# Weight-stream loading on the sync engine: first ring of chunks issued between the input tiles, next layer's first ring issued at the end of each layer, flat padded stream in DRAM

A Trainium2 kernel in raw Bass, reviewed for correctness before it was run.

## The reference

~~~python
import jax
import jax.numpy as jnp
from jax import lax
import numpy as np
D_MODEL = 1024
BATCH = 1
SEQ = 512
DEPTH = 2
D_MIX = D_MODEL
RET_HEADS = 8
RET_DK = 64
RET_DV = 64
RET_CHUNK = 128
ROPE_BASE = 10000.0
NSA_HEADS = 8
NSA_KV_HEADS = 2
NSA_GROUP = NSA_HEADS // NSA_KV_HEADS
NSA_DH = 64
CMP_BLOCK = 32
CMP_STRIDE = 16
CMP_HIDDEN = 4 * NSA_DH
SLC_BLOCK = 64
SLC_TOPN = 16
WINDOW = 512
Q_BLOCK = 128
D_FF = 2816
CONV_WIDTH = 3
RMS_EPS = 1e-6
SEL_FORCE = 1e3
NEG_INF = -1e30
IN_SPLITS = (RET_HEADS * RET_DK, RET_HEADS * RET_DK, RET_HEADS * RET_DV, RET_HEADS * RET_DV, NSA_HEADS * NSA_DH, 6 * NSA_KV_HEADS * NSA_DH, 3 * NSA_HEADS)
IN_COLS = 2 * RET_HEADS * RET_DK + 2 * RET_HEADS * RET_DV + NSA_HEADS * NSA_DH + 6 * NSA_KV_HEADS * NSA_DH + 3 * NSA_HEADS
kernel_name = 'hybrid_retnet_nsa_convffn_sandwich'
def rms_norm(x, g):
    xf = x.astype(jnp.float32)
    y = xf * lax.rsqrt(jnp.mean(xf * xf, axis=-1, keepdims=True) + RMS_EPS)
    return (y * g.astype(jnp.float32)).astype(x.dtype)
def masked_softmax(s, mask):
    s = jnp.where(mask, s.astype(jnp.float32), NEG_INF)
    m = jnp.max(s, axis=-1, keepdims=True)
    e = jnp.where(mask, jnp.exp(s - m), 0.0)
    return e / jnp.maximum(jnp.sum(e, axis=-1, keepdims=True), 1e-30)
def rotary(x, pos):
    half = x.shape[-1] // 2
    inv = 1.0 / (ROPE_BASE ** jnp.linspace(0.0, 1.0, half, dtype=jnp.float32))
    ang = pos.astype(jnp.float32)[:, None] * inv[None, :]
    cos = jnp.cos(ang)[:, None, :].astype(x.dtype)
    sin = jnp.sin(ang)[:, None, :].astype(x.dtype)
    x1, x2 = x[..., :half], x[..., half:]
    return jnp.concatenate([x1 * cos - x2 * sin, x1 * sin + x2 * cos], axis=-1)
def retention(q, k, v, g):
    B, T, _ = q.shape
    H, C = RET_HEADS, RET_CHUNK
    N = T // C
    pos = jnp.arange(T)
    q = rotary(q.reshape(B, T, H, RET_DK), pos)
    k = rotary(k.reshape(B, T, H, RET_DK), pos) * (RET_DK ** -0.5)
    v = v.reshape(B, T, H, RET_DV)
    to_chunks = lambda a: a.reshape(B, N, C, H, a.shape[-1]).transpose(0, 3, 1, 2, 4)
    q, k, v = to_chunks(q), to_chunks(k), to_chunks(v)
    log_g = jnp.log(1.0 - 2.0 ** (-5.0 - jnp.arange(H, dtype=jnp.float32)))
    i = jnp.arange(C, dtype=jnp.float32)
    diff = i[:, None] - i[None, :]
    dmask = jnp.where(diff >= 0, jnp.exp(jnp.maximum(diff, 0.0)[None] * log_g[:, None, None]), 0.0).astype(q.dtype)
    zeta = jnp.exp((C - 1 - i)[None, :] * log_g[:, None]).astype(q.dtype)
    xi = jnp.exp((i + 1)[None, :] * log_g[:, None]).astype(q.dtype)
    chunk_decay = jnp.exp(C * log_g).astype(q.dtype)
    scores = jnp.einsum('bhncd,bhnsd->bhncs', q, k) * dmask[None, :, None]
    o_inner = jnp.einsum('bhncs,bhnse->bhnce', scores, v)
    kv = jnp.einsum('bhncd,bhnce->bhnde', k, v * zeta[None, :, None, :, None])
    def step(state, kv_n):
        return chunk_decay[None, :, None, None] * state + kv_n, state
    _, states = lax.scan(step, jnp.zeros_like(kv[:, :, 0]), jnp.moveaxis(kv, 2, 0))
    states = jnp.moveaxis(states, 0, 2)
    o_cross = jnp.einsum('bhncd,bhnde->bhnce', q * xi[None, :, None, :, None], states)
    o = (o_inner + o_cross).astype(jnp.float32)
    o = o * lax.rsqrt(jnp.mean(o * o, axis=-1, keepdims=True) + RMS_EPS)
    o = o.transpose(0, 2, 3, 1, 4).reshape(B, T, H * RET_DV).astype(g.dtype)
    return jax.nn.silu(g) * o
def compress(k, pos_emb, w1, b1, w2, b2):
    T = k.shape[2]
    nc = (T - CMP_BLOCK) // CMP_STRIDE + 1
    idx = jnp.arange(nc)[:, None] * CMP_STRIDE + jnp.arange(CMP_BLOCK)[None, :]
    blk = k[:, :, idx, :] + pos_emb
    z = blk.reshape(blk.shape[0], blk.shape[1], nc, CMP_BLOCK * NSA_DH)
    return jax.nn.gelu(z @ w1 + b1) @ w2 + b2
def nsa(nq, nkv, ngate, kpos, kw1, kb1, kw2, kb2, vpos, vw1, vb1, vw2, vb2):
    B, T, _ = nq.shape
    Hk, G, dh = NSA_KV_HEADS, NSA_GROUP, NSA_DH
    q = nq.reshape(B, T, Hk, G, dh).transpose(0, 2, 3, 1, 4)
    kv = nkv.reshape(B, T, 6, Hk, dh).transpose(2, 0, 3, 1, 4)
    gates = jax.nn.sigmoid(ngate.astype(jnp.float32)).reshape(B, T, Hk, G, 3).astype(nq.dtype)
    kc = compress(kv[0], kpos, kw1, kb1, kw2, kb2)
    vc = compress(kv[1], vpos, vw1, vb1, vw2, vb2)
    nc = kc.shape[2]
    ns = T // SLC_BLOCK
    n_sel = min(SLC_TOPN, ns)
    ks_blk = kv[2].reshape(B, Hk, ns, SLC_BLOCK, dh)
    vs_blk = kv[3].reshape(B, Hk, ns, SLC_BLOCK, dh)
    kw_p = jnp.pad(kv[4], ((0, 0), (0, 0), (WINDOW, 0), (0, 0)))
    vw_p = jnp.pad(kv[5], ((0, 0), (0, 0), (WINDOW, 0), (0, 0)))
    ci = jnp.arange(nc)
    sj = jnp.arange(ns)
    c_start = ci * CMP_STRIDE
    overlap = ((c_start[:, None] < (sj[None, :] + 1) * SLC_BLOCK) & (c_start[:, None] + CMP_BLOCK > sj[None, :] * SLC_BLOCK)).astype(jnp.float32)
    bi = jnp.arange(B)[:, None, None, None]
    hi = jnp.arange(Hk)[None, :, None, None]
    scale = dh ** -0.5
    nb = T // Q_BLOCK
    def block(b):
        s0 = b * Q_BLOCK
        t = s0 + jnp.arange(Q_BLOCK)
        qb = lax.dynamic_slice_in_dim(q, s0, Q_BLOCK, axis=3) * scale
        gb = lax.dynamic_slice_in_dim(gates, s0, Q_BLOCK, axis=1).transpose(0, 2, 3, 1, 4)
        sc = jnp.einsum('bhgqd,bhcd->bhgqc', qb, kc)
        mc = (c_start + CMP_BLOCK - 1)[None, :] <= t[:, None]
        pc = masked_softmax(sc, mc)
        o_cmp = jnp.einsum('bhgqc,bhcd->bhgqd', pc.astype(vc.dtype), vc)
        imp = jnp.einsum('bhqc,cs->bhqs', jnp.sum(pc, axis=2), overlap)
        cur = t // SLC_BLOCK
        forced = (sj[None, :] == 0) | (sj[None, :] == cur[:, None]) | (sj[None, :] == cur[:, None] - 1)
        causal_blk = sj[None, :] * SLC_BLOCK <= t[:, None]
        score = jnp.where(causal_blk, imp + jnp.where(forced, SEL_FORCE, 0.0), NEG_INF)
        _, sel = lax.top_k(score, n_sel)
        kg = ks_blk[bi, hi, sel]
        vg = vs_blk[bi, hi, sel]
        ss = jnp.einsum('bhgqd,bhqnkd->bhgqnk', qb, kg).reshape(B, Hk, G, Q_BLOCK, n_sel * SLC_BLOCK)
        pos_s = (sel[..., None] * SLC_BLOCK + jnp.arange(SLC_BLOCK)).reshape(B, Hk, 1, Q_BLOCK, n_sel * SLC_BLOCK)
        ps = masked_softmax(ss, pos_s <= t[:, None]).reshape(B, Hk, G, Q_BLOCK, n_sel, SLC_BLOCK)
        o_slc = jnp.einsum('bhgqnk,bhqnkd->bhgqd', ps.astype(vg.dtype), vg)
        kwb = lax.dynamic_slice_in_dim(kw_p, s0, Q_BLOCK + WINDOW, axis=2)
        vwb = lax.dynamic_slice_in_dim(vw_p, s0, Q_BLOCK + WINDOW, axis=2)
        pw = s0 - WINDOW + jnp.arange(Q_BLOCK + WINDOW)
        mw = (pw[None, :] <= t[:, None]) & (pw[None, :] > t[:, None] - WINDOW) & (pw[None, :] >= 0)
        pwin = masked_softmax(jnp.einsum('bhgqd,bhkd->bhgqk', qb, kwb), mw)
        o_win = jnp.einsum('bhgqk,bhkd->bhgqd', pwin.astype(vwb.dtype), vwb)
        return gb[..., 0:1] * o_cmp + gb[..., 1:2] * o_slc + gb[..., 2:3] * o_win
    o = lax.map(block, jnp.arange(nb))
    return o.transpose(1, 0, 4, 2, 3, 5).reshape(B, T, NSA_HEADS * dh)
def conv_ffn(h, w_up, conv_w, conv_b, w_down):
    u = h @ w_up
    u = lax.conv_general_dilated(u, conv_w[:, None, :], (1,), [(CONV_WIDTH - 1, 0)], dimension_numbers=('NWC', 'WIO', 'NWC'), feature_group_count=u.shape[-1]) + conv_b
    a, v = jnp.split(u, 2, axis=-1)
    return (jax.nn.gelu(a) * v) @ w_down
def setup_inputs(seed: int = 0) -> dict:
    key = jax.random.key(seed)
    ks = jax.random.split(key, 24)
    nrm = lambda k, shape, s: jax.random.normal(k, shape, jnp.float32) * s
    gain = lambda k: 1.0 + 0.05 * jax.random.normal(k, (DEPTH, D_MODEL), jnp.float32)
    L = CMP_BLOCK * NSA_DH
    return {
        'x': nrm(ks[0], (BATCH, SEQ, D_MODEL), 1.0),
        'ln_mix_pre': gain(ks[1]),
        'ln_mix_post': gain(ks[2]),
        'ln_ffn_pre': gain(ks[3]),
        'ln_ffn_post': gain(ks[4]),
        'w_in': nrm(ks[5], (DEPTH, D_MODEL, IN_COLS), D_MODEL ** -0.5),
        'w_out': nrm(ks[6], (DEPTH, D_MIX, D_MODEL), D_MIX ** -0.5),
        'cmp_k_pos': nrm(ks[7], (DEPTH, CMP_BLOCK, NSA_DH), 0.1),
        'cmp_k_w1': nrm(ks[8], (DEPTH, L, CMP_HIDDEN), L ** -0.5),
        'cmp_k_b1': nrm(ks[9], (DEPTH, CMP_HIDDEN), 0.01),
        'cmp_k_w2': nrm(ks[10], (DEPTH, CMP_HIDDEN, NSA_DH), CMP_HIDDEN ** -0.5),
        'cmp_k_b2': nrm(ks[11], (DEPTH, NSA_DH), 0.01),
        'cmp_v_pos': nrm(ks[12], (DEPTH, CMP_BLOCK, NSA_DH), 0.1),
        'cmp_v_w1': nrm(ks[13], (DEPTH, L, CMP_HIDDEN), L ** -0.5),
        'cmp_v_b1': nrm(ks[14], (DEPTH, CMP_HIDDEN), 0.01),
        'cmp_v_w2': nrm(ks[15], (DEPTH, CMP_HIDDEN, NSA_DH), CMP_HIDDEN ** -0.5),
        'cmp_v_b2': nrm(ks[16], (DEPTH, NSA_DH), 0.01),
        'ffn_w_up': nrm(ks[17], (DEPTH, D_MODEL, 2 * D_FF), D_MODEL ** -0.5),
        'ffn_conv_w': nrm(ks[18], (DEPTH, CONV_WIDTH, 2 * D_FF), CONV_WIDTH ** -0.5),
        'ffn_conv_b': nrm(ks[19], (DEPTH, 2 * D_FF), 0.01),
        'ffn_w_down': nrm(ks[20], (DEPTH, D_FF, D_MODEL), D_FF ** -0.5),
    }
def reference(x, ln_mix_pre, ln_mix_post, ln_ffn_pre, ln_ffn_post, w_in, w_out, cmp_k_pos, cmp_k_w1, cmp_k_b1, cmp_k_w2, cmp_k_b2, cmp_v_pos, cmp_v_w1, cmp_v_b1, cmp_v_w2, cmp_v_b2, ffn_w_up, ffn_conv_w, ffn_conv_b, ffn_w_down):
    bounds = np.cumsum(IN_SPLITS)[:-1].tolist()
    for l in range(DEPTH):
        h = rms_norm(x, ln_mix_pre[l])
        proj = h @ w_in[l]
        rq, rk, rv, rg, nq, nkv, ngate = jnp.split(proj, bounds, axis=-1)
        y_ret = retention(rq, rk, rv, rg)
        y_nsa = nsa(nq, nkv, ngate, cmp_k_pos[l], cmp_k_w1[l], cmp_k_b1[l], cmp_k_w2[l], cmp_k_b2[l], cmp_v_pos[l], cmp_v_w1[l], cmp_v_b1[l], cmp_v_w2[l], cmp_v_b2[l])
        mix = jnp.concatenate([y_ret, y_nsa], axis=-1) @ w_out[l]
        x = x + rms_norm(mix, ln_mix_post[l])
        h = rms_norm(x, ln_ffn_pre[l])
        f = conv_ffn(h, ffn_w_up[l], ffn_conv_w[l], ffn_conv_b[l], ffn_w_down[l])
        x = x + rms_norm(f, ln_ffn_post[l])
    return x
_drawn_inputs = setup_inputs
def setup_inputs(seed=0):
    import zlib
    import numpy as np
    out = dict(_drawn_inputs(seed))
    spreads = {}
    factors = {'cmp_k_pos': 6.716,
     'cmp_k_b1': 64.0,
     'cmp_k_b2': 64.0,
     'cmp_v_b1': 8.0,
     'cmp_v_b2': 4.471,
     'ffn_conv_b': 4.197}
    for name, (base, spread) in spreads.items():
        noise = np.random.default_rng([zlib.crc32(name.encode()), seed]).standard_normal(out[name].shape)
        drawn = base * np.exp(spread * noise) if base else spread * noise
        out[name] = jnp.asarray(drawn.astype(out[name].dtype))
    for name, factor in factors.items():
        out[name] = (out[name] * factor).astype(out[name].dtype)
    return out
~~~

## The kernel before

This version passed the check below.

Parts that the change does not touch are left out, as marked.

~~~python
from contextlib import ExitStack
import numpy as np
import concourse.bass as bass
from concourse import mybir
F32 = mybir.dt.float32
F32R = mybir.dt.float32r
BF16 = mybir.dt.bfloat16
ACT = mybir.ActivationFunctionType
ALU = mybir.AluOpType
AXX = mybir.AxisListType.X
P = 128
DEPTH, SEQ, D = 2, 512, 1024
T = SEQ // P
KD = D // P
RH, DK = 8, 64
NH, NKV, DH = 8, 2, 64
G = NH // NKV
CB, CS = 32, 16
NC = (SEQ - CB) // CS + 1
NCP = 32
HID = 4 * DH
FF = 2816
KF = FF // P
EPS = 1e-6
NEG = -1e30
NEG_GUARD = -1e29
SM = DH ** -0.5
EB = 3
SB = 8
CW = 1024
RING = 4
C_T = 0
C_TV = C_T + 16
NTV = 2 * NKV * DH + 3 * NH
# ... lines 35 to 39 left out
C_WO = C_F2 + 6
C_UP = C_WO + 8
C_DN = C_UP + 2 * KF
NCH = C_DN + KF
O_COS, O_SIN, O_NSIN = 0, 128, 256
O_DM = 384
O_XI = O_DM + RH * P
O_ZE = O_XI + 4 * P
O_BD = O_ZE + RH
O_DE = O_BD + P
O_ID = O_DE + 4
O_CA = O_ID + P
O_CM = O_CA + P
O_II = O_CM + T * NCP
NCONST = O_II + P // 2
Q_POS = 0
# ... lines 56 to 58 left out
Q_CV = Q_B2K + 2
NPAR = Q_CV + 2 * KF * 4
MIDDLE = [("turn", 0), ("chunk", C_F0), ("score", 0), ("chunk", C_F1), ("out", 0), ("turn", 1),
# ... lines 62 to 65 left out
RET_NORM_AFTER = {C_W1K + 1: 0, C_W1V + 1: 1, C_W1V + 3: 2, C_F2 + 1: 3}
def build(nc, x_in, wstream, gains, pars, b2v_in, consts, x_out):
    ctx = ExitStack()
    with ctx:
        def sb(name, shape, dt=F32, stack=ctx):
            return stack.enter_context(nc.sbuf_tensor(name, shape, dt))
        sems = {}
        def sem(name, per_layer, start=0):
            s = ctx.enter_context(nc.semaphore(name))
            sems[name] = (s, per_layer, start)
            return s
        def upto(s, layer, count):
            per, start = next((n, f) for q, n, f in sems.values() if q is s)
            assert count + start > 0, s
            return layer * per + (count + start)
        const = sb("const", [P, NCONST])
        ident_b = sb("ident_b", [P, P], BF16)
# ... lines 83 to 86 left out
        act_lo = sb("act_lo", [P, KD, SEQ], F32R)
        raw = sb("raw", [P, RING, CW])
        w_hi = sb("w_hi", [P, RING, CW], F32R)
        w_lo = sb("w_lo", [P, RING, CW], F32R)
        g_mix_pre = sb("g_mix_pre", [P, D])
        g_rest = sb("g_rest", [P, 3, D])
# ... lines 93 to 112 left out
        VS = sb("VS", [P, T, 2 * NKV, 2 * DH], F32R)
# ... lines 114 to 141 left out
        with ExitStack() as att:
            pt_h = sb("pt_h", [P, 2, G * P], F32R, att)
            pt_l = sb("pt_l", [P, 2, G * P], F32R, att)
            E = sb("E", [P, EB, G, SEQ], F32, att)
            QS = sb("QS", [P, NH, SEQ], F32R, att)
            KH = sb("KH", [P, 2 * NKV, SEQ], F32R, att)
            KL = sb("KL", [P, 2 * NKV, SEQ], F32R, att)
# ... lines 149 to 156 left out
        bank = ctx.enter_context(nc.psum_tensor("bank", [P, 8, 512], F32))
# ... lines 158 to 168 left out
        AHEAD = 8
        raw_loaded = [sem(f"raw_loaded{s}", 16 * len(range(s, NCH, RING))) for s in range(RING)]
        hi_ready = sem("hi_ready", NCH)
        lo_ready = sem("lo_ready", NCH, start=RING)
        w_used = sem("w_used", NCH, start=RING)
        x_loaded = [sem(f"x_loaded{t}", 0) for t in range(T)]
        masks_loaded = sem("masks_loaded", 0)
        tables_loaded = sem("tables_loaded", 0)
# ... lines 177 to 231 left out
        NU = T * NKV * 2
        JOBS = []
# ... lines 234 to 243 left out
        NI = T * NKV + 2 * NKV * T * (T + 1) // 2
# ... lines 245 to 261 left out
        Y_BANK = (5, 3, 4, 5)
        KC_AT = HID + 2 * NKV * NCP
        ff_hi = lambda k: g_hi[:, k, :] if k < 2 else act_hi[:, (k - 2) % KD, :]
        ff_lo = lambda k: g_lo[:, k, :] if k < 2 else act_lo[:, (k - 2) % KD, :]
        WO_CHUNK_AT = {NI - 8: C_WO + 2, NI - 5: C_WO + 3}
        Q_BANK = (4, 5, 3, 4)
        EARLY_JOBS = {1: (0, 1), 2: (2, 3, 4), 3: (5, 6, 7)}
        UNITS = [(i, g, b) for i in reversed(range(T)) for g in range(NKV) for b in range(2)]
        query_tile = lambda v: (T - 1 - v // NKV, v % NKV)
        ITEMS = []
        UNIT_ITEMS = []
        for n, (i, g, b) in enumerate(UNITS):
            at = len(ITEMS)
            ITEMS += [(n, n // 2, j) for j in range(i + 1)]
            if b == 1:
                ITEMS.append((None, n // 2, 0))
            UNIT_ITEMS.append(range(at, len(ITEMS)))
        assert len(ITEMS) == NI
        FIRST_OF_V = {v: min(k for k, it in enumerate(ITEMS) if it[1] == v) for v in range(T * NKV)}
        LAST_OF_V = {v: max(k for k, it in enumerate(ITEMS) if it[1] == v) for v in range(T * NKV)}
# ... lines 282 to 285 left out
            if room < width or 2 * width > SEQ:
                slot, room, after = (slot + 1) % EB, SEQ, last_user.get((slot + 1) % EB)
            E_AT.append((slot, SEQ - room))
            E_AFTER.append(after)
            room -= width
            last_user[slot] = n
        SCORES_AT = {}
        for z, (n, r, count) in enumerate(JOBS):
            if n >= 2:
                before = UNIT_ITEMS[n - 2]
                at = before[0] + r * len(before) // G
                if count > 1:
                    at = 0
                SCORES_AT[z] = max(at, SCORES_AT.get(z - 1, -1) + (1 if count > 1 else 0),
                                   SCORES_AT.get(z - 2, -1) + 1,
                                   last_turn(E_AFTER[n]) if E_AFTER[n] is not None else 0)
                assert SCORES_AT[z] + 2 <= UNIT_ITEMS[n][0]
        jobs_at = lambda k: [z for z, at in SCORES_AT.items() if at == k]
        pairs_at = lambda k: [(JOBS[z][0], p) for z in jobs_at(k) for p in range(2)
                              if JOBS[z][1] < 2 * p + 2 <= JOBS[z][1] + JOBS[z][2]]
        RS_PRE1 = lambda t: 2 * t
        RS_RET = lambda n: 8 + 2 * n
        RS_POST2 = lambda t: 36 + 3 * t
        SQ_PRE1 = lambda t: t
        SQ_POST2 = lambda t: 16 + 2 * t
        MID_NORMS = [("post", 0), ("pre", 0), ("post", 1), ("post", 2), ("pre", 1), ("pre", 2), ("post", 3), ("pre", 3)]
        ACT_MID = [("post", 0), ("pre", 0), ("post", 1), ("post", 2), ("pre", 1), ("halves", 0), ("pre", 2),
                   ("chunks", 3), ("post", 3), ("halves", 1), ("halves", 2), ("pre", 3), ("halves", 3)]
        DVE_MID = [("post", 0), ("pre", 0), ("post", 1), ("post", 2), ("pre", 1), ("halves", 0), ("pre", 2),
                   ("halves", 1), ("halves", 2), ("post", 3), ("pre", 3), ("halves", 3)]
        RS_MID, SQ_MID, rs, sq = {}, {}, 16, 4
        for what in MID_NORMS:
            RS_MID[what], SQ_MID[what] = rs, sq
            rs, sq = (rs + 3, sq + 2) if what[0] == "post" else (rs + 2, sq + 1)
        def slot_free(eng, s, layer, c):
            before = c - RING if c >= RING else max(range(c, NCH, RING)) - NCH
            eng.wait_ge(s, layer * NCH + (before + 1 + RING))
        def chunk_used(eng, layer, c):
            eng.wait_ge(w_used, layer * NCH + (c + 1 + RING))
        def tile_done(eng, layer, done, block_no, t, last_chunk):
            if t < T - 1:
                eng.wait_ge(done, upto(done, layer, (T - 1) * block_no + t + 1))
            else:
                chunk_used(eng, layer, last_chunk)
        block = ctx.enter_context(nc.Block())
        @block.sync
        def _(sp):
            sp.dma_start(x[:, 0, :], x_in[0:P, :]).then_inc(x_loaded[0], 16)
            sp.dma_start(g_mix_pre[:], gains[0, 0:1, 0:D].broadcast_to([P, D])).then_inc(mixpre_loaded, 16)
            sp.dma_start(const[:, O_ID:NCONST], consts[:, O_ID:NCONST]).then_inc(masks_loaded, 16)
            for t in range(1, T):
                sp.dma_start(x[:, t, :], x_in[t * P:(t + 1) * P, :]).then_inc(x_loaded[t], 16)
            sp.dma_start(const[:, 0:O_ID], consts[:, 0:O_ID]).then_inc(tables_loaded, 16)
            def load(layer, c, s, quad=None):
                if quad is None:
                    slot_free(sp, lo_ready, layer, c)
                    sp.dma_start(raw[:, s, :], wstream[layer, c]).then_inc(raw_loaded[s], 16)
                else:
                    sp.wait_ge(lo_ready, layer * NCH + quad * RING + (s + 1))
                    sp.dma_start(raw[:, s, :], wstream[layer, quad * RING + s]).then_inc(raw_loaded[s], 16)
            with sp.Fori(0, DEPTH) as l:
                for c in range(RING):
                    load(l, c, c)
                sp.wait_ge(x_step, upto(x_step, l, 0))
                sp.dma_start(par[:], pars[l]).then_inc(par_loaded, 16)
                sp.dma_start(b2v[:], b2v_in[l, 0:1, :].broadcast_to([NCP, DH])).then_inc(par_loaded, 16)
                sp.dma_start(g_rest[:].rearrange("p a d -> p (a d)"),
                             gains[l, 1:2, :].broadcast_to([P, 3 * D])).then_inc(par_loaded, 16)
                with sp.Fori(1, C_UP // RING) as quad:
                    for s in range(RING):
                        load(l, None, s, quad)
                sp.wait_ge(h_ready, upto(h_ready, l, 4))
                sp.dma_start(g_mix_pre[:], gains[l + 1, 0:1, 0:D].broadcast_to([P, D]))\
                    .then_inc(mixpre_loaded, 16)
                with sp.Fori(C_UP // RING, NCH // RING) as quad:
                    for s in range(RING):
                        load(l, None, s, quad)
                for c in range(NCH // RING * RING, NCH):
                    load(l, c, c % RING)
            for t in range(T):
                sp.wait_ge(x_step, upto(x_step, DEPTH - 1, 12 + 3 * (t + 1)))
                sp.dma_start(x_out[t * P:(t + 1) * P, :], x[:, t, :]).then_inc(stored, 16)
            sp.wait_ge(stored, 16 * T)
            sp.wait_ge(mixpre_loaded, 16 * (DEPTH + 1))
        @block.gpsimd
        def _(pool):
            pool.sem_inc(lo_ready, RING)
            pool.sem_inc(rstd_step, 1)
            nc.gpsimd.memset(minus_half[:], -0.5).then_inc(half_set, 1)
            nc.gpsimd.memset(eps1[:], EPS).then_inc(half_set, 1)
            nc.gpsimd.memset(eps4[:], 4.0 * EPS).then_inc(half_set, 1)
            nc.gpsimd.memset(minus_one[:], -1.0).then_inc(half_set, 1)
            pool.wait_ge(half_set, 4)
            def split_lo(layer, c):
                s = c % RING
                pool.wait_ge(hi_ready, upto(hi_ready, layer, c + 1))
                slot_free(pool, w_used, layer, c)
                nc.gpsimd.tensor_tensor(w_lo[:, s, :], raw[:, s, :], r32(w_hi[:, s, :]), ALU.subtract)\
                    .then_inc(lo_ready, 1)
            def split_lo_quad(layer, quad):
                for s in range(RING):
                    pool.wait_ge(hi_ready, layer * NCH + quad * RING + (s + 1))
                    pool.wait_ge(w_used, layer * NCH + quad * RING + (s + 1))
                    nc.gpsimd.tensor_tensor(w_lo[:, s, :], raw[:, s, :], r32(w_hi[:, s, :]),
                                            ALU.subtract).then_inc(lo_ready, 1)
            def inv_root(layer, step, source, eps, with_eps, out):
                nc.gpsimd.tensor_tensor(with_eps, source, eps, ALU.add).then_inc(rstd_step, 1)
                pool.wait_ge(rstd_step, upto(rstd_step, layer, step + 1))
                nc.gpsimd.tensor_tensor(out, with_eps, minus_half[:, 0:out.shape[-1]], ALU.pow)\
                    .then_inc(rstd_step, 1)
            def inv_root_pre(layer, step, sq, col):
                pool.wait_ge(sq_done, upto(sq_done, layer, sq + 1))
                inv_root(layer, step, sq_sum[:, sq:sq + 1], eps1[:], mean_eps[:, col:col + 1], rstd[:, col:col + 1])
            def inv_root_post(layer, step, sq, col):
                pool.wait_ge(sq_done, upto(sq_done, layer, sq + 2))
                nc.gpsimd.tensor_tensor(mean[:, col:col + 1], sq_sum[:, sq:sq + 1], sq_sum[:, sq + 1:sq + 2],
                                        ALU.add).then_inc(rstd_step, 1)
                pool.wait_ge(rstd_step, upto(rstd_step, layer, step + 1))
                inv_root(layer, step + 1, mean[:, col:col + 1], eps1[:], mean_eps[:, col:col + 1],
                         rstd[:, col:col + 1])
            with pool.Fori(0, DEPTH) as l:
                for t in range(T):
                    inv_root_pre(l, RS_PRE1(t), SQ_PRE1(t), 4 * t)
                    split_lo(l, t)
                with pool.Fori(1, C_F0 // RING) as quad:
                    split_lo_quad(l, quad)
                for c in range(C_F0, C_F2 + 4):
                    split_lo(l, c)
                    if c in RET_NORM_AFTER:
                        n = RET_NORM_AFTER[c]
                        pool.wait_ge(head_sum, upto(head_sum, l, n + 1))
                        if n:
                            pool.wait_ge(y_step, upto(y_step, l, 2 * n - 1))
                            pool.wait_ge(rstd_step, upto(rstd_step, l, RS_RET(n)))
# ... lines 420 to 436 left out
                def out_rest(v):
                    i, g = query_tile(v)
                    dst = (slice(None), slice(4 + 2 * g, 6 + 2 * g), slice(i * P, (i + 1) * P))
                    pool.wait_ge(oh_done, upto(oh_done, l, v + 1))
                    nc.gpsimd.tensor_tensor(act_lo[dst], o_f[:], r32(act_hi[dst]), ALU.subtract).then_inc(ol_done, 1)
# ... lines 442 to 453 left out
                for what, t in MID_NORMS:
# ... lines 455 to 457 left out
                    if what == "post":
                        inv_root_post(l, RS_MID[what, t], SQ_MID[what, t], 4 * t + 1)
                    else:
                        inv_root_pre(l, RS_MID[what, t], SQ_MID[what, t], 4 * t + 2)
                for c in range(C_UP + 2, C_UP + RING):
                    split_lo(l, c)
                with pool.Fori(C_UP // RING + 1, NCH // RING) as quad:
                    split_lo_quad(l, quad)
                for c in range(NCH // RING * RING, NCH):
                    split_lo(l, c)
                for t in range(T):
                    inv_root_post(l, RS_POST2(t), SQ_POST2(t), 4 * t + 3)
        @block.scalar
        def _(act):
            def hi(layer, c):
                s = c % RING
                act.wait_ge(raw_loaded[s], upto(raw_loaded[s], layer, 16 * (c // RING + 1)))
                slot_free(act, w_used, layer, c)
                nc.scalar.activation(w_hi[:, s, :], raw[:, s, :], ACT.Copy).then_inc(hi_ready, 1)
            def hi_quad(layer, quad, s):
                act.wait_ge(raw_loaded[s], layer * sems[f"raw_loaded{s}"][1] + quad * 16 + 16)
                act.wait_ge(w_used, layer * NCH + quad * RING + (s + 1))
                nc.scalar.activation(w_hi[:, s, :], raw[:, s, :], ACT.Copy).then_inc(hi_ready, 1)
            def square_pre(layer, t, sq):
                act.wait_ge(sq_done, upto(sq_done, layer, sq))
# ... lines 483 to 495 left out
            act.sem_inc(sq_done, 1)
            with act.Fori(0, DEPTH) as l:
                for t in range(T):
                    act.wait_ge(x_loaded[t], 16)
                    act.wait_ge(x_step, upto(x_step, l, 3 * (t + 1) - 12))
                    square_pre(l, t, SQ_PRE1(t))
# ... lines 502 to 581 left out
                def exps(z):
# ... lines 583 to 585 left out
                    act.wait_ge(m_step, upto(m_step, l, 2 * z + 2))
                    if E_AFTER[n] is not None:
                        act.wait_ge(pt_done, upto(pt_done, l, last_turn(E_AFTER[n]) + 1))
                    if n >= SB:
# ... lines 590 to 613 left out
                def p_round(k):
                    rows = NCP if ITEMS[k][0] is None else P
                    act.wait_ge(pt_done, upto(pt_done, l, k + 1))
                    if k >= 2:
# ... lines 618 to 646 left out
                for what, t in ACT_MID:
# ... lines 648 to 653 left out
                    elif what == "pre":
                        act.wait_ge(x_step, upto(x_step, l, 3 * t + 3))
                        square_pre(l, t, SQ_MID[what, t])
                    else:
                        act_halves(l, 4 + t, t)
                hi(l, C_UP + 3)
                def conv_first(it, p, s):
                    act.wait_ge(w_used, l * NCH + it * RING + (C_UP + 2 * p + s + 1 + RING))
                    act.wait_ge(g_ready, l * KF + it * 2 + 1)
                    col = it * 2 + (s * KF + p)
# ... lines 664 to 685 left out
                for k in range(2, KF):
                    act.wait_ge(w_used, upto(w_used, l, C_DN + max(k - 1 - KD, 0)))
                    ff_round(k)
                    if C_DN + k + RING - 3 < NCH and k >= 3:
                        hi(l, C_DN + k + RING - 3)
                for t in range(T):
                    tile_done(act, l, dn_done, 0, t, NCH - 1)
                    square_post(l, t, SQ_POST2(t))
        @block.vector
        def _(dve):
            def minus(out, a, b):
                return nc.vector.tensor_tensor(out, a, b, ALU.subtract)
            def normalise(layer, n, t, gain, rs, col):
                if n % 4 >= 2:
# ... lines 700 to 727 left out
            with dve.Fori(0, DEPTH) as l:
# ... lines 729 to 769 left out
                def turned(n):
# ... lines 771 to 775 left out
                    if n < T - 1:
                        if n:
                            dve.wait_ge(kv_done, upto(kv_done, l, n))
                        else:
                            dve.wait_ge(rv_ready, upto(rv_ready, l, 4))
                        nc.vector.tensor_tensor(vz[:].rearrange("p (h e) -> p h e", h=RH),
# ... lines 782 to 792 left out
                def states(n):
                    if n == T - 1:
                        return
                    dve.wait_ge(kv_done, upto(kv_done, l, n + 1))
                    kv = bank[:, 7, :].rearrange("p (a c) -> p a c", a=4)
                    bd = bdiag.unsqueeze(1).broadcast_to([P, 4, P])
                    if n == 0:
                        nc.vector.tensor_tensor(state[:], kv, bd, ALU.mult).then_inc(state_step, 1)
                        return
                    at = 3 * n - 2
                    dve.wait_ge(state_step, upto(state_step, l, at))
# ... lines 804 to 823 left out
                def z_build(s):
                    if s == 0:
                        nc.vector.memset(zf[:, :, :, NC:NCP], 0.0).then_inc(z_step, 1)
                    else:
                        dve.wait_ge(z_l, upto(z_l, l, 1))
                    chunk_used(dve, l, C_F0 + s)
# ... lines 830 to 843 left out
                for what, n in MIDDLE:
# ... lines 845 to 858 left out
                    if what == "chunk" and n in (C_W1K + 3, C_W1V + 3):
                        which = 0 if n == C_W1K + 3 else 1
                        chunk_used(dve, l, n)
                        if which:
# ... lines 863 to 925 left out
                def p_rest(k):
                    rows = NCP if ITEMS[k][0] is None else P
                    dve.wait_ge(pth, upto(pth, l, k + 1))
                    minus(pt_l[0:rows, k % 2, :], bank[0:rows, 3 + k % 3, :], r32(pt_h[0:rows, k % 2, :]))\
# ... lines 930 to 940 left out
                NR = T * NKV * G
# ... lines 942 to 948 left out
                dve.wait_ge(c_step, upto(c_step, l, 2))
                nc.vector.tensor_scalar(c_stat[:], c_stat[:], NEG_GUARD, None, ALU.max).then_inc(c_step, 1)
                dve.wait_ge(c_step, upto(c_step, l, 3))
                for a in range(2):
# ... lines 953 to 956 left out
                def compressed_step(k):
# ... lines 958 to 960 left out
                    if k == 3:
                        dve.wait_ge(c_step, upto(c_step, l, 5))
                        nc.vector.tensor_scalar(c_rec[:], c_rec[:], 1e-30, None, ALU.max).then_inc(c_step, 1)
                    if k == 4:
                        dve.wait_ge(c_step, upto(c_step, l, 6))
# ... lines 966 to 986 left out
                for what, t in DVE_MID:
                    if what == "post":
                        add_branch(l, 3 * t, t, g_rest[:, 0, :], RS_MID[what, t], 4 * t + 1)
                    elif what == "pre":
                        dve.wait_ge(x_step, upto(x_step, l, 3 * t + 3))
                        normalise(l, 4 + t, t, g_rest[:, 1, :], RS_MID[what, t], 4 * t + 2)
                    else:
                        act_rests(l, 4 + t, t)
                taps = par[:, Q_CV:Q_CV + 8 * KF].rearrange("p (n q) -> p n q", q=4)
# ... lines 996 to 1026 left out
        def _(pe):
            mm = nc.tensor.matmul
            def arrived(layer, c):
                pe.wait_ge(lo_ready, upto(lo_ready, layer, c + 1))
            def passes(a, b):
                return ((a[0], b[0]), (a[0], b[1]), (a[1], b[0]))
            def turn_h(layer, n, t):
                pe.wait_ge(h_ready, upto(h_ready, layer, n + 1))
# ... lines 1035 to 1037 left out
                last.then_inc(h_turned, 1)
            def token_block(layer, first, width, b0, done, before, by_tile=False, turn=None):
                order = [(c, t) for t in range(T) for c in range(4)] if by_tile else \
                        [(c, t) for c in range(4) for t in range(T)]
                for c, t in order:
# ... lines 1043 to 1070 left out
            pe.wait_ge(const_cast, 3)
            with pe.Fori(0, DEPTH) as l:
                def turn_pre1(t):
                    pe.wait_ge(x_step, upto(x_step, l, 3 * (t + 1) - 12))
                    turn_h(l, t, t)
                turn_pre1(0)
                def before_t(blk):
                    def f(c, t):
                        if c:
                            return
                        if blk == 0:
                            pe.wait_ge(act_l, upto(act_l, l, 2 * t + 2))
# ... lines 1083 to 1088 left out
                        if blk == 4:
                            pe.wait_ge(rv_ready, upto(rv_ready, l, t + 1))
                    return f
                token_block(l, C_T, 512, 4, t_done, before_t(0), by_tile=True,
                            turn=lambda t: turn_pre1(t + 1) if t + 1 < T else None)
                for blk in range(1, 4):
                    token_block(l, C_T + 4 * blk, 512, 4 if blk % 2 == 0 else 0, t_done, before_t(blk))
                token_block(l, C_TV, NTV, 4, t_done, before_t(4))
                def turn_qk(n):
                    pe.wait_ge(sg_ready, upto(sg_ready, l, 4))
                    if n:
                        pe.wait_ge(qk_copied, upto(qk_copied, l, 2 * n))
                        pe.wait_ge(qx_ready, upto(qx_ready, l, n))
                    else:
                        pe.wait_ge(rot_step, upto(rot_step, l, 32))
                    for m, src in ((0, qr), (1, kr)):
# ... lines 1105 to 1108 left out
                def scores(n):
                    pe.wait_ge(qk_copied, upto(qk_copied, l, 2 * n + 2))
                    if n:
                        pe.wait_ge(st_masked, upto(st_masked, l, 2 * n))
                    else:
                        pe.wait_ge(vg_dve, upto(vg_dve, l, 8))
                    for hd in range(RH):
# ... lines 1116 to 1164 left out
                for what, n in MIDDLE:
# ... lines 1166 to 1173 left out
                    if what == "chunk":
                        if n <= C_F1:
                            feature_tile(l, n, n - C_F0)
                        elif n < C_W1V:
                            first_layer(0, n)
                        else:
                            first_layer(1, n)
                def second_layer():
# ... lines 1182 to 1193 left out
                def job_scores(z):
# ... lines 1195 to 1197 left out
                    if z >= 3:
                        pe.wait_ge(e_done, upto(e_done, l, heads_through[z - 3]))
                    else:
                        pe.wait_ge(kc_f, upto(kc_f, l, 1))
                        pe.wait_ge(vc_f, upto(vc_f, l, 1))
# ... lines 1203 to 1253 left out
                for n in range(T):
                    if n == 2:
                        compressed_scores(3)
                    if n < 3:
                        pe.wait_ge(q_l, upto(q_l, l, 2 * n + 4))
                    else:
                        pe.wait_ge(y_l, upto(y_l, l, 1))
                    for a in range(4):
# ... lines 1262 to 1264 left out
                def turn_p(k):
                    n, v, j = ITEMS[k]
                    if k >= 3:
                        pe.wait_ge(ptl, upto(ptl, l, k - 2))
                    else:
                        pe.wait_ge(y_l, upto(y_l, l, 4))
                    if n is None:
                        pe.wait_ge(c_step, upto(c_step, l, 9))
                        for r in range(G):
                            last = nc.tensor.transpose(bank[0:NCP, 3 + k % 3, r * P:(r + 1) * P],
                                                       cE[:, query_tile(v)[0] * NH + v % NKV * G + r, :], ident)
                    else:
                        for r in range(G):
                            if j == 0:
# ... lines 1279 to 1282 left out
                def product(k):
# ... lines 1284 to 1286 left out
                    if first:
                        if v >= 2:
                            pe.wait_ge(of_done, upto(of_done, l, 2 * (v - 1)))
                        else:
                            pe.wait_ge(c_step, upto(c_step, l, 4))
                    if n is None:
                        pe.wait_ge(vc_l, upto(vc_l, l, 1))
                        g = v % NKV
                        w, rows = VcS[:, g, :], NCP
                    else:
                        i, g, b = UNITS[n]
                        w, rows = VS[:, j, 2 * b + g, :], P
# ... lines 1299 to 1309 left out
                for half in range(2):
# ... lines 1311 to 1320 left out
                    token_block(l, C_WO + 4 * half, 512, 4 * half, wo_done, before, by_tile=(half == 1),
                                turn=turn_done if half else None)
                def turn_next(t):
                    pe.wait_ge(x_step, upto(x_step, l, 3 * t + 2))
                    turn_h(l, 4 + t, t)
                def up_tile(s, first, end):
                    for k in range(KD):
                        cols = slice(k * P, (k + 1) * P)
                        for n, (a, v) in enumerate(passes((w_hi[:, s, cols], w_lo[:, s, cols]),
                                                          (act_hi[:, k, first:end], act_lo[:, k, first:end]))):
                            last = mm(bank[:, s, first:end], a, v, start=(k == 0 and n == 0),
                                      stop=(k == KD - 1 and n == 2))
                    return last
                early = SEQ - P
                turn_next(1)
# ... lines 1336 to 1347 left out
                with pe.Fori(1, KF // 2) as it:
                    for s in range(RING):
                        pe.wait_ge(lo_ready, l * NCH + it * RING + (C_UP + s + 1 + RING))
                        pe.wait_ge(cv_step, l * (4 * KF) + it * 8 + (2 * s + 2))
                        up_tile(s, 0, SEQ).then_inc(w_used, 1)
                def down(k, t, half):
# ... lines 1354 to 1357 left out
                    rows = (ff_hi(k)[:, t * P:(t + 1) * P], ff_lo(k)[:, t * P:(t + 1) * P])
                    cols = slice(512 * half, 512 * half + 512)
                    for n, (a, b) in enumerate(passes(rows, (w_hi[:, s, cols], w_lo[:, s, cols]))):
                        last = mm(bank[:, t + 4 * half, :], a, b, start=(k == 0 and n == 0),
                                  stop=(k == KF - 1 and n == 2))
                    return last
                for k in range(2):
                    for t in range(T):
                        down(k, t, 1)
                pe.wait_ge(cv_step, upto(cv_step, l, 4 * KF))
                for k in range(2):
                    for t in range(T):
                        last = down(k, t, 0)
                    last.then_inc(w_used, 1)
                head = [(k, t) for k in range(2, KF - RING) for t in range(T)]
                tail = [(k, t) for t in range(T) for k in range(KF - RING, KF)]
                for k, t in head + tail:
                    down(k, t, 0)
                    last = down(k, t, 1)
                    if t == T - 1:
                        last.then_inc(w_used, 1)
                    elif k == KF - 1:
                        last.then_inc(dn_done, 1)
def _constants():
    f = np.float32
    out = np.zeros((P, NCONST), f)
    inv = f(1.0) / f(10000.0) ** np.linspace(0.0, 1.0, DK // 2, dtype=f)
    ang = (np.arange(SEQ, dtype=f)[:, None] * inv[None, :]).astype(f)
    tab = lambda a: a.astype(f).reshape(T, P, DK // 2).transpose(1, 0, 2).reshape(P, -1)
    out[:, O_COS:O_SIN], out[:, O_SIN:O_NSIN], out[:, O_NSIN:O_DM] = tab(np.cos(ang)), tab(np.sin(ang)), tab(-np.sin(ang))
    log_g = np.log(f(1.0) - f(2.0) ** (f(-5.0) - np.arange(RH, dtype=f))).astype(f)
    i = np.arange(P, dtype=f)
    diff = i[None, :] - i[:, None]
    scale = f(DK ** -0.5)
    dm = np.where(diff >= 0, np.exp(np.maximum(diff, 0)[None] * log_g[:, None, None]), 0).astype(f)
    out[:, O_DM:O_XI] = (dm * scale).transpose(1, 0, 2).reshape(P, -1)
    xi = np.exp((i + 1)[None, :] * log_g[:, None]).astype(f)
    out[:, O_XI:O_ZE] = np.repeat(xi.reshape(4, 2, 1, P), DK, axis=2).reshape(4, P, P).transpose(1, 0, 2).reshape(P, -1)
    out[:, O_ZE:O_BD] = np.exp((P - 1 - i)[:, None] * log_g[None, :])
    out[:DK, O_BD:O_BD + DK] = scale
    out[DK:, O_BD + DK:O_DE] = scale
    out[:, O_DE:O_ID] = np.repeat(np.exp(P * log_g).astype(f).reshape(4, 2), DK, axis=1).T
    out[:, O_ID:O_CA] = np.eye(P, dtype=f)
    out[:, O_CA:O_CM] = np.where(np.arange(P)[None, :] <= np.arange(P)[:, None], 0, NEG)
    tok = np.arange(SEQ).reshape(T, P).T[:, :, None]
    c = np.arange(NCP)[None, None, :]
    out[:, O_II:] = np.tile(np.eye(P // 2, dtype=f), (2, 1))
    out[:, O_CM:O_II] = np.where((c < NC) & (c * CS + CB - 1 <= tok), 0, NEG).reshape(P, -1)
    return out
def _stream(w_in, w_out, kw1, vw1, w_up, w_down):
    st = np.zeros((DEPTH, NCH, P, CW), np.float32)
    def token(c0, w):
        n = w.shape[-1]
        st[:, c0:c0 + 4, :, :2 * n] = w.reshape(DEPTH, 4, 2, P, n).transpose(0, 1, 3, 2, 4).reshape(DEPTH, 4, P, 2 * n)
    def feature(c, w):
        st[:, c] = w.reshape(DEPTH, KD, P, P).transpose(0, 2, 1, 3).reshape(DEPTH, P, CW)
    r = RH * DK
    for b in range(4):
        token(C_T + 4 * b, w_in[:, :, b * r:(b + 1) * r])
    nq, kv = 4 * r, 4 * r + NH * DH
    col = lambda s: w_in[:, :, kv + s * NKV * DH:kv + (s + 1) * NKV * DH]
    token(C_TV, np.concatenate([col(3), col(5), w_in[:, :, kv + 6 * NKV * DH:]], axis=-1))
    feature(C_F0, col(0))
    feature(C_F1, col(1))
    for c0, w in ((C_W1K, kw1), (C_W1V, vw1)):
        st[:, c0:c0 + 4] = w.reshape(DEPTH, 4, 4, P, HID).transpose(0, 1, 3, 2, 4).reshape(DEPTH, 4, P, CW)
    feature(C_F2, col(2))
    feature(C_F2 + 1, col(4))
    for f in range(4):
        feature(C_F2 + 2 + f, w_in[:, :, nq + f * P:nq + (f + 1) * P])
    for half in range(2):
        token(C_WO + 4 * half, w_out[:, :, half * 512:(half + 1) * 512])
    for n in range(KF):
        feature(C_UP + 2 * n, w_up[:, :, n * P:(n + 1) * P])
        feature(C_UP + 2 * n + 1, w_up[:, :, FF + n * P:FF + (n + 1) * P])
    st[:, C_DN:] = w_down.reshape(DEPTH, KF, P, D)
    return st
def _parameters(kpos, vpos, kb1, vb1, kw2, vw2, kb2, conv_w, conv_b):
    out = np.zeros((DEPTH, P, NPAR), np.float32)
    for s, pos in enumerate((kpos, vpos)):
        out[:, :, Q_POS + 16 * s:Q_POS + 16 * s + 16] = pos.reshape(DEPTH, 16, P).transpose(0, 2, 1)
    for s, b in enumerate((kb1, vb1)):
        out[:, :, Q_B1 + 2 * s:Q_B1 + 2 * s + 2] = b.reshape(DEPTH, 2, P).transpose(0, 2, 1)
    for s, w in enumerate((kw2, vw2)):
        out[:, :, Q_W2 + 2 * DH * s:Q_W2 + 2 * DH * (s + 1)] = w.reshape(DEPTH, 2, P, DH).transpose(0, 2, 1, 3).reshape(DEPTH, P, -1)
    out[:, :DH, Q_B2K] = kb2
    taps = np.concatenate([conv_w, conv_b[:, None]], axis=1)
    out[:, :, Q_CV:] = taps.reshape(DEPTH, 4, 2 * KF, P).transpose(0, 3, 2, 1).reshape(DEPTH, P, -1)
    return out
def kernel(x, ln_mix_pre, ln_mix_post, ln_ffn_pre, ln_ffn_post, w_in, w_out, cmp_k_pos, cmp_k_w1, cmp_k_b1,
           cmp_k_w2, cmp_k_b2, cmp_v_pos, cmp_v_w1, cmp_v_b1, cmp_v_w2, cmp_v_b2, ffn_w_up, ffn_conv_w,
           ffn_conv_b, ffn_w_down):
    import concourse.bacc as bacc
    from concourse.bass_utils import run_bass_kernel_spmd
    a = lambda v: np.asarray(v)
    gains = np.zeros((DEPTH + 1, 2, 3 * D), np.float32)
    gains[:DEPTH, 0, :D] = a(ln_mix_pre)
    gains[:DEPTH, 1, :D], gains[:DEPTH, 1, D:2 * D] = a(ln_mix_post), a(ln_ffn_pre)
    gains[:DEPTH, 1, 2 * D:] = a(ln_ffn_post)
    arrays = {
        "x_in": a(x).reshape(SEQ, D),
        "wstream": _stream(a(w_in), a(w_out), a(cmp_k_w1), a(cmp_v_w1), a(ffn_w_up), a(ffn_w_down)),
        "gains": gains,
        "pars": _parameters(a(cmp_k_pos), a(cmp_v_pos), a(cmp_k_b1), a(cmp_v_b1), a(cmp_k_w2), a(cmp_v_w2),
                            a(cmp_k_b2), a(ffn_conv_w), a(ffn_conv_b)),
        "b2v_in": a(cmp_v_b2).reshape(DEPTH, 1, DH),
        "consts": _constants(),
    }
    nc = bacc.Bacc("TRN2", target_bir_lowering=False, num_devices=1)
    args = {n: nc.dram_tensor(n, v.shape, mybir.dt.from_np(v.dtype), kind="ExternalInput").ap()
            for n, v in arrays.items()}
    x_out = nc.dram_tensor("x_out", (SEQ, D), F32, kind="ExternalOutput").ap()
    build(nc, **args, x_out=x_out)
    r = run_bass_kernel_spmd(nc, [arrays], core_ids=[0])
    return r.results[0]["x_out"].reshape(1, SEQ, D)
~~~

## The change

The first four weight chunks should reach SBUF as early as possible, so the sync engine issues them before the layer loop, alternating with the tiles of `x` and ahead of the large table load. Each layer then ends by loading the first four chunks of the next layer. To keep that uniform, the DRAM stream becomes one flat array indexed by `layer * NCH + chunk`, with `RING` zero chunks after the last layer. The loads of this padding are awaited before the program ends.

~~~diff
--- before.py
+++ after.py
@@ -332,41 +332,42 @@
         def _(sp):
             sp.dma_start(x[:, 0, :], x_in[0:P, :]).then_inc(x_loaded[0], 16)
             sp.dma_start(g_mix_pre[:], gains[0, 0:1, 0:D].broadcast_to([P, D])).then_inc(mixpre_loaded, 16)
             sp.dma_start(const[:, O_ID:NCONST], consts[:, O_ID:NCONST]).then_inc(masks_loaded, 16)
-            for t in range(1, T):
-                sp.dma_start(x[:, t, :], x_in[t * P:(t + 1) * P, :]).then_inc(x_loaded[t], 16)
+            for t in range(T):
+                sp.dma_start(raw[:, t, :], wstream[t]).then_inc(raw_loaded[t], 16)
+                if t + 1 < T:
+                    sp.dma_start(x[:, t + 1, :], x_in[(t + 1) * P:(t + 2) * P, :]).then_inc(x_loaded[t + 1], 16)
             sp.dma_start(const[:, 0:O_ID], consts[:, 0:O_ID]).then_inc(tables_loaded, 16)
-            def load(layer, c, s, quad=None):
-                if quad is None:
-                    slot_free(sp, lo_ready, layer, c)
-                    sp.dma_start(raw[:, s, :], wstream[layer, c]).then_inc(raw_loaded[s], 16)
-                else:
+            def load_quad(layer, quad):
+                for s in range(RING):
                     sp.wait_ge(lo_ready, layer * NCH + quad * RING + (s + 1))
-                    sp.dma_start(raw[:, s, :], wstream[layer, quad * RING + s]).then_inc(raw_loaded[s], 16)
+                    sp.dma_start(raw[:, s, :], wstream[layer * NCH + quad * RING + s]).then_inc(raw_loaded[s], 16)
             with sp.Fori(0, DEPTH) as l:
-                for c in range(RING):
-                    load(l, c, c)
                 sp.wait_ge(x_step, upto(x_step, l, 0))
                 sp.dma_start(par[:], pars[l]).then_inc(par_loaded, 16)
                 sp.dma_start(b2v[:], b2v_in[l, 0:1, :].broadcast_to([NCP, DH])).then_inc(par_loaded, 16)
                 sp.dma_start(g_rest[:].rearrange("p a d -> p (a d)"),
                              gains[l, 1:2, :].broadcast_to([P, 3 * D])).then_inc(par_loaded, 16)
                 with sp.Fori(1, C_UP // RING) as quad:
-                    for s in range(RING):
-                        load(l, None, s, quad)
+                    load_quad(l, quad)
                 sp.wait_ge(h_ready, upto(h_ready, l, 4))
                 sp.dma_start(g_mix_pre[:], gains[l + 1, 0:1, 0:D].broadcast_to([P, D]))\
                     .then_inc(mixpre_loaded, 16)
                 with sp.Fori(C_UP // RING, NCH // RING) as quad:
-                    for s in range(RING):
-                        load(l, None, s, quad)
+                    load_quad(l, quad)
                 for c in range(NCH // RING * RING, NCH):
-                    load(l, c, c % RING)
+                    slot_free(sp, lo_ready, l, c)
+                    sp.dma_start(raw[:, c % RING, :], wstream[l * NCH + c]).then_inc(raw_loaded[c % RING], 16)
+                for c in range(RING):
+                    slot_free(sp, lo_ready, l + 1, c)
+                    sp.dma_start(raw[:, c, :], wstream[(l + 1) * NCH + c]).then_inc(raw_loaded[c], 16)
             for t in range(T):
                 sp.wait_ge(x_step, upto(x_step, DEPTH - 1, 12 + 3 * (t + 1)))
                 sp.dma_start(x_out[t * P:(t + 1) * P, :], x[:, t, :]).then_inc(stored, 16)
             sp.wait_ge(stored, 16 * T)
+            for s in range(RING):
+                sp.wait_ge(raw_loaded[s], upto(raw_loaded[s], DEPTH, 16))
             sp.wait_ge(mixpre_loaded, 16 * (DEPTH + 1))
         @block.gpsimd
         def _(pool):
             pool.sem_inc(lo_ready, RING)
@@ -1404,9 +1405,10 @@
     out[:, O_II:] = np.tile(np.eye(P // 2, dtype=f), (2, 1))
     out[:, O_CM:O_II] = np.where((c < NC) & (c * CS + CB - 1 <= tok), 0, NEG).reshape(P, -1)
     return out
 def _stream(w_in, w_out, kw1, vw1, w_up, w_down):
-    st = np.zeros((DEPTH, NCH, P, CW), np.float32)
+    stream = np.zeros((DEPTH * NCH + RING, P, CW), np.float32)
+    st = stream[:DEPTH * NCH].reshape(DEPTH, NCH, P, CW)
     def token(c0, w):
         n = w.shape[-1]
         st[:, c0:c0 + 4, :, :2 * n] = w.reshape(DEPTH, 4, 2, P, n).transpose(0, 1, 3, 2, 4).reshape(DEPTH, 4, P, 2 * n)
     def feature(c, w):
@@ -1430,9 +1432,9 @@
     for n in range(KF):
         feature(C_UP + 2 * n, w_up[:, :, n * P:(n + 1) * P])
         feature(C_UP + 2 * n + 1, w_up[:, :, FF + n * P:FF + (n + 1) * P])
     st[:, C_DN:] = w_down.reshape(DEPTH, KF, P, D)
-    return st
+    return stream
 def _parameters(kpos, vpos, kb1, vb1, kw2, vw2, kb2, conv_w, conv_b):
     out = np.zeros((DEPTH, P, NPAR), np.float32)
     for s, pos in enumerate((kpos, vpos)):
         out[:, :, Q_POS + 16 * s:Q_POS + 16 * s + 16] = pos.reshape(DEPTH, 16, P).transpose(0, 2, 1)
~~~

## The check

The check is the build for the chip, then a run in the instruction-level simulator with its race detector on. The run must end, and the outputs must be finite and agree with the reference within bounds. The ways it can end:

A. it passes
B. a data race: two accesses to the same memory (SBUF, PSUM or DRAM) that nothing orders, a PSUM bank conflict among them
C. a semaphore race: a wait that different increments can meet, or an increment or clear that is not ordered with a wait and can change what the wait sees
D. deadlock or hang: instructions wait on each other for ever, whether the build finds the cycle, the simulator stops, or the run times out
E. NaN or inf turns up in an output or on the way
F. wrong values: finite, but they differ from the reference by more than the check allows
G. a read of memory that was never written or still holds another tile's data, or an access out of bounds
H. the build refuses the kernel: no space, an operand or instruction that the hardware rules do not allow, or a check of the builder such as low-precision accumulation
I. the chip stops the program with an error

## The review, before the run

The change touches only the sync queue and the host layout of `wstream`. The constants are `C_UP` = 44, `C_DN` = 88, `NCH` = 110 and `RING` = 4. `NCH` is not a multiple of four, so the wrap between layers deserves the least trust.

**Coverage of chunks.** The prologue loads chunks 0–3. `Fori(1, 11)` loads 4–43, `Fori(11, 27)` loads 44–107, and the tail loads 108 and 109 into slots 0 and 1. Chunks 0–3 of the next layer follow. No chunk is missed or loaded twice.

**Wrap waits on `lo_ready`.** `slot_free(sp, lo_ready, l + 1, c)` gives `before` = -2, -1, -4, -3 for c = 0..3. The waits are (l+1)·110 + 3, +4, +1, +2. With the initial 4 from `pool.sem_inc(lo_ready, RING)`, these mean that chunks 108, 109, 106 and 107 of layer l are split, which are the last occupants of slots 0, 1, 2 and 3. The old code at the head of layer l+1 waited for the same numbers. In the last layer the highest wait is 224, and `lo_ready` ends at 4 + 220 = 224, so it is met exactly.

**WAR on `raw`.** `raw` is read by ACT (`hi`) and by Pool (`split_lo`). Pool waits for `hi_ready` before it subtracts, so one `lo_ready` count covers both readers. The prologue loads need no wait because nothing has used the slots yet. Quad 1 waits for s + 5, which is chunk s split.

**Counts on `raw_loaded[s]`.** Per layer they are 448, 448, 432, 432. ACT waits for `layer * per + 16 * (c // RING + 1)`. Layer 1, chunk 0 needs 464 on slot 0, which is 28 loads of layer 0 plus the wrap load. The prologue supplies the first 16 for layer 0. The final wait `upto(raw_loaded[s], DEPTH, 16)` is 912 or 880, equal to 57 or 55 loads, so the padding loads are drained.

**Two DMAs on one semaphore.** The Trainium skill's DMA page warns that partial increments of two DMAs in flight can satisfy a wait. Here each load of a slot waits for the split of the previous occupant, which followed the full count. At most one load per `raw_loaded[s]` is in flight, including across the wrap and for the padding.

**Deadlock.** The loads at the end of layer l depend only on Pool's progress through layer l. That depends on loads already issued. The wait for `x_step` and the parameter loads come after them, the same order as before. The output stores now follow the padding loads, and no engine waits for those stores except sync itself.

**Bounds.** The largest index is 2·110 + 3 = 223 into 224 rows. The quad loops reach 110 + 107 = 217. The kernel already used `gains[l + 1, ...]` as a register index, and sums of `layer * NCH` and `quad * RING` already appeared in waits. The new expressions are of the same kind.

**Host layout.** `stream[:DEPTH * NCH]` is a contiguous leading slice, so `.reshape(DEPTH, NCH, P, CW)` is a view. Writes through `st` land in `stream`, which is returned. The padding is zeros, and no engine reads it from SBUF.

**Other prologue traffic.** The `x` tiles keep one semaphore each, with `x_loaded[t + 1]` loaded for t = 0..2. `masks_loaded`, `tables_loaded` and `mixpre_loaded` keep their counts. The alternation only moves issue order, and no consumer relied on the order in the queue.

**Parameter reuse.** `par`, `b2v` and `g_rest` are still guarded by `x_step` at the layer's start, and the `g_mix_pre` reload by `h_ready`.

**Numerics.** The data and the arithmetic are unchanged.

The remaining doubt is the lowering of `(l + 1) * NCH + c` in a wait and an address, and any use of `wstream` or `raw` in lines not shown.

Chances: A 93%, B 1.5%, C 1%, D 1.5%, E 0.3%, F 0.7%, G 0.7%, H 1%, I 0.3%.

Forecast: A

## The result

The version passed the check.

## Which parts matter

Each of these was run through the same check:

- the change without its part at lines 369 to 369 (from `sp.wait_ge(mixpre_loaded, 16 * (DEPTH + 1))`) of the kernel before: passed the check

## Why

The data path is unchanged. What could break is the hand-over between layers, the counts and the new DRAM indices.

**Reuse of `raw` at the wrap.** The old occupant of a slot is read by ACT in `hi` and by Pool in `split_lo` (chunks 108 and 109) or `split_lo_quad` (106 and 107). Pool's subtraction waits for `hi_ready` and then raises `lo_ready`, so one count covers both readers. The new loads wait through `slot_free(sp, lo_ready, l + 1, c)`. With `NCH` = 110, `before` is -2, -1, -4, -3. The waits are (l+1)·110 plus 3, 4, 1, 2.

Counting the initial 4, these stand for the splits of chunks 108, 109, 106 and 107, the last occupants of slots 0 to 3. Passing `l` instead of `l + 1` would ask for at most l·110 + 4, reached long before. The load would then overwrite a slot still in use, or add a second load in flight on its semaphore (not run).

**The last layer.** There the highest wait is 224, and `lo_ready` ends at 4 + 220 = 224. In code order, sync's wait for that value stands after its load of chunk 109. Pool's split of chunk 109 is the increment that meets it. Of the sync queue, that split needs only loads already issued, so no circle closes.

**Counts on `raw_loaded`.** The old loads at the head of the loop are gone. The prologue supplies layer 0's first four and each layer's end supplies the next. Slots 0 and 1 take 28 loads per layer, slots 2 and 3 take 27. ACT's wait for layer 1, chunk 0 is 448 + 16 = 464, which is 28 loads plus the wrap load. Keeping the old head loads as well would have shifted every later count (not run).

**One load in flight per slot.** Each load after a slot's first waits for the split of the slot's previous occupant, and that split followed the full count of its load. No wait on `raw_loaded[s]` can be filled by parts of two loads.

**Bounds and layout.** The largest index is 2·110 + 3 = 223, and `stream` has 224 rows. Without the `RING` extra rows the padding loads would run past the array (not run). `stream[:DEPTH * NCH]` is a contiguous leading slice, so its `reshape` is a view and the writes through `st` reach the returned array. A copy there would have left the weights zero (not run).

**The final wait.** The one part that was left out is the loop `sp.wait_ge(raw_loaded[s], upto(raw_loaded[s], DEPTH, 16))`. The check passes without it, so it carries nothing the check depends on. Its targets, 912 and 880, equal 57 and 55 loads and are therefore met when it is present. Nothing reads the padding afterwards. The run does not say whether those loads finish anyway during the last layer's remaining work, or whether the check would accept loads unfinished at the end.

The evidence shows no timing, so it does not settle whether the earlier loads make the kernel faster. The wrap waits and the padding rows were not removed in any run; that they are needed rests on the counting.

## On a chip

The Trainium skill's DMA page says a load's increments may arrive engine by engine and that only the full 16 means the data landed. The code keeps at most one load per `raw_loaded[s]` in flight, so nothing shown suggests a different result on a chip. What a chip does if the program ends with the padding loads unfinished rests on nothing shown.

## The review in hindsight

The forecast was right. The deciding step was "Wrap waits on `lo_ready`", which worked out the four waits, named chunks 108, 109, 106 and 107, and checked that the last layer reaches exactly 224. The counts of `raw_loaded[s]` and the view made by `reshape` closed two other ways to fail.

The review computed the final drain correctly as 57 and 55 loads. It did not ask whether that drain was needed, and the run without it shows that the check does not need it. This is no flaw in the forecast. Its remaining doubts, the lowering of `(l + 1) * NCH + c` and uses of `wstream` or `raw` in lines not shown, were answered by the pass.

## What to carry to other kernels

When loads for the next trip move to the end of the current one, recompute the wait for each slot with real numbers, above all when the stream length is not a multiple of the ring. Check the last trip separately: its waits must be reachable and its extra loads must stay inside the array. Check also that each slot keeps one load in flight per semaphore, since parts of two DMAs can otherwise fill one wait. A closing wait on unread loads may be something a simulator run can pass without, as here, where sync still waits for the output stores that it issues after those loads.
